# A change to a kernel

A Trainium2 kernel in Tile for eight cores. Each change is traced through the code before it is run; then its result is given, and at the end why.

## The inputs

From the reference program:

~~~python
D_MODEL = 1024
BATCH = 1
SEQ = 256
DEPTH = 1
DEC_BATCH = 1
DEC_SEQ = 512
PAST_LEN = 128
HEAD_DIM = 64
N_HEADS_A = D_MODEL // (2 * HEAD_DIM)
N_HEADS_B = D_MODEL // (2 * HEAD_DIM)
N_KV_B = 2
GQA_GROUP = N_HEADS_B // N_KV_B
WIDTH_A = N_HEADS_A * HEAD_DIM
WIDTH_B = N_HEADS_B * HEAD_DIM
MIX_WIDTH = WIDTH_A + WIDTH_B
KV_WIDTH_B = N_KV_B * HEAD_DIM
IN_COLS = 3 * WIDTH_A + WIDTH_B + 2 * KV_WIDTH_B
DILATED_BRANCHES = ((128, 1), (512, 4), (2048, 16))
WINDOW_B = 128
BLOCK_B = 128
ROPE_THETA = 500000.0
ROPE_DIM = HEAD_DIM // 4
D_FF = 4 * D_MODEL
EPS = 1e-6
NEG_BIG = -1e30
kernel_name = "hymba_dilated_swa_encoder"
_drawn_inputs = setup_float32
def setup_float32(seed: int = 0) -> dict:
    key = jax.random.key(0)
    ks = jax.random.split(key, 16)
    f32 = jnp.float32
    def gain(k, n):
        return 1.0 + 0.01 * jax.random.normal(k, (DEPTH, n), f32)
    return {
        "x_prompt": jax.random.normal(ks[0], (BATCH, SEQ, D_MODEL), f32),
        "x_sample": jax.random.normal(ks[1], (DEC_BATCH, DEC_SEQ, D_MODEL), f32),
        "norm_attn": gain(ks[2], D_MODEL),
        "w_in": jax.random.normal(ks[3], (DEPTH, D_MODEL, IN_COLS), f32) * D_MODEL ** -0.5,
        "q_norm_a": gain(ks[4], HEAD_DIM),
        "k_norm_a": gain(ks[5], HEAD_DIM),
        "q_norm_b": gain(ks[6], HEAD_DIM),
        "k_norm_b": gain(ks[7], HEAD_DIM),
        "sink_b": 0.5 * jax.random.normal(ks[8], (DEPTH, N_HEADS_B), f32),
        "out_norm_a": gain(ks[9], WIDTH_A),
        "out_norm_b": gain(ks[10], WIDTH_B),
        "w_o": jax.random.normal(ks[11], (DEPTH, MIX_WIDTH, D_MODEL), f32) * MIX_WIDTH ** -0.5,
        "norm_mlp": gain(ks[12], D_MODEL),
        "w_up": jax.random.normal(ks[13], (DEPTH, D_MODEL, D_FF), f32) * D_MODEL ** -0.5,
        "w_down": jax.random.normal(ks[14], (DEPTH, D_FF, D_MODEL), f32) * D_FF ** -0.5,
    }
def setup_float32(seed=0):
    import zlib
    import numpy as np
    out = dict(_drawn_inputs(seed))
    spreads = {}
    factors = {'norm_attn': 4.259,
     'q_norm_a': 8.0,
     'k_norm_a': 8.0,
     'q_norm_b': 8.0,
     'k_norm_b': 8.0,
     'sink_b': 8.0,
     'out_norm_a': 8.0,
     'out_norm_b': 8.0,
     'norm_mlp': 7.547}
    for name, (base, spread) in spreads.items():
        noise = np.random.default_rng([zlib.crc32(name.encode()), seed]).standard_normal(out[name].shape)
        drawn = base * np.exp(spread * noise) if base else spread * noise
        out[name] = __import__('jax').numpy.asarray(drawn.astype(out[name].dtype))
    for name, factor in factors.items():
        out[name] = (out[name] * factor).astype(out[name].dtype)
    return out
def setup_inputs():
    return {k: jnp.asarray(v).astype(jnp.bfloat16) for k, v in setup_float32(0).items()}
~~~

## The kernel

This version passes the check below.

~~~python
import numpy as np
from concourse import bass, mybir
from concourse.replica_groups import get_cc_xor_peer_info
F32, F16, BF16, I32 = mybir.dt.float32, mybir.dt.float16, mybir.dt.bfloat16, mybir.dt.uint32
ACTF = mybir.ActivationFunctionType
ALU = mybir.AluOpType
AX = mybir.AxisListType
ENG = mybir.EngineType
EPS = 1e-6
NEG = -30000.0
ARMS = 128
def input_shard_spec():
    return {
        "w_o": (None, None, "hbm"),
        "w_up": (None, None, "hbm"),
        "w_down": (None, None, "hbm"),
    }
def _tables():
    r = np.arange(128)[:, None]
    c = np.arange(128)[None, :]
    ma = np.zeros((128, 7, 128), np.float32)
    for p in range(7):
        d = np.abs(128 * (3 - p) + r - c)
        n = (d <= 64).astype(int) + ((d % 4 == 0) & (d <= 256)) + (d % 16 == 0)
        ma[:, p] = np.where(n > 0, np.log(np.maximum(n, 1)), NEG)
    mb = np.zeros((128, 3, 128), np.float32)
    for p in range(3):
        d = np.abs(128 * (1 - p) + r - c)
        mb[:, p] = np.where(d <= 128, 0.0, NEG)
    ident = np.eye(128, dtype=np.float32)
    consts = np.concatenate([ident, ma.reshape(128, -1), mb.reshape(128, -1)], axis=1).astype(np.float16)
    inv = 500000.0 ** (-np.arange(8, dtype=np.float32) * 2.0 / 16)
    ang = np.arange(512, dtype=np.float32)[:, None] * inv[None, :].astype(np.float32)
    cos = np.concatenate([np.cos(ang), np.cos(ang)], axis=1)
    sin = np.concatenate([np.sin(ang), -np.sin(ang)], axis=1)
    cs = np.stack([cos, sin], axis=1).reshape(4, 128, 2, 16).transpose(1, 0, 2, 3)
    return consts, np.ascontiguousarray(cs.reshape(128, 128), dtype=np.float32)
def kernel(tc, ins, outs):
    nc = tc.nc
    V, S, P, G, Y = nc.vector, nc.scalar, nc.tensor, nc.gpsimd, nc.sync
    ds = bass.ds
    consts_np, cs_np = _tables()
    consts_d = nc.inline_tensor(consts_np, name="consts16")
    cs_d = nc.inline_tensor(cs_np, name="ropetab")
    pid = Y.partition_id()
    par = Y.snap(pid % 2)
    grp = Y.snap(pid // 2)
    kvg = Y.snap(pid // 4)
    groups = [list(range(8))]
    def peer(arm, x):
        return get_cc_xor_peer_info(arm.logical, x, node_id_4=arm.node_id_4)
    def incs(arm, r, q):
        i = get_cc_xor_peer_info(arm.logical - r + q, r ^ q, node_id_4=arm.node_id_4)
        return bin(i.peer_dma_mask).count("1")
    def send(cc, p, dst, src, sem):
        cc.remote_dma(dst, src, remote_sem=sem, pid=p.peer_pid, routing_id=p.peer_routing_id, dma_engine_mask=p.peer_dma_mask)
    with tc.sbuf_pool(name="sb", bufs=1) as sb, tc.sbuf_pool(name="wk", bufs=3) as wk, tc.manual_schedule(), \
            tc.psum_pool(name="psY", bufs=1) as psY:
        def T(shape, dt, name):
            return sb.tile(shape, dt, name=name)
        xs = T([128, 6, 1024], BF16, "xs")
        xT = T([128, 8, 768], BF16, "xT")
        I16 = T([128, 128], F16, "I16")
        ibf = T([128, 128], BF16, "ibf")
        zz = T([128, 512], BF16, "zz")
        one1 = T([1, 128], BF16, "one1")
        rows = T([8, 128], BF16, "rows")
        rows2 = T([16, 128], BF16, "rows2")
        gat = T([128, 8], BF16, "gat")
        cols = T([128, 16], F32, "cols")
        vec = T([1, 4, 64], BF16, "vec")
        snk = T([128, 1], BF16, "snk")
        nsnk = T([128, 1], F32, "nsnk")
        wraw = T([128, 8, 6, 64], BF16, "wraw")
        win = T([128, 8, 384], F16, "win")
        msk = T([128, 1280], F16, "msk")
        MA, MB = msk[:, 0:896], msk[:, 896:1280]
        csab = T([128, 4, 2, 16], F32, "csab")
        rt = T([128, 4, 4, 2, 16], F32, "rt")
        gb = T([128, 4, 64], F32, "gb")
        gcol = T([128, 1], F32, "gcol")
        gk = T([128, 1], F32, "gk")
        qT = T([128, 2, 768], F16, "qT")
        kT = T([128, 768], F16, "kT")
        va = T([128, 6, 2, 64], F16, "va")
        smB = [T([128, 385], F32, "smB%d" % i) for i in range(3)]
        wo = T([128, 8, 512], BF16, "wo")
        wup = T([128, 8, 2048], BF16, "wup")
        wdn = T([128, 32, 512], BF16, "wdn")
        mixd = T([128, 768], F16, "mixd")
        mrp = T([128, 8, 64], F16, "mrp")
        mrs = T([128, 8, 128], F16, "mrs")
        xrp = T([128, 4, 64], BF16, "xrp")
        xrs = T([128, 4, 128], BF16, "xrs")
        x1p_o = T([128, 4, 64], BF16, "x1p_o")
        x1s_o = T([128, 4, 128], BF16, "x1s_o")
        x1p_r = T([128, 4, 64], BF16, "x1p_r")
        x1s_r = T([128, 4, 128], BF16, "x1s_r")
        xgp = T([128, 8, 64], BF16, "xgp")
        xgs = T([128, 8, 128], BF16, "xgs")
        x1sq = T([128, 192], BF16, "x1sq")
        u2 = [T([128, 16, 64], BF16, "u2_p"), T([128, 16, 128], BF16, "u2_s")]
        u2r = [T([128, 16, 64], BF16, "u2r_p"), T([128, 16, 128], BF16, "u2r_s")]
        outp = T([64, 512], BF16, "outp")
        outs_ = T([128, 512], BF16, "outs_")
        blkd = T([128, 128], BF16, "blkd")
        dum = T([128, 1], F32, "dum")
        epsc = T([128, 1], F32, "epsc")
        onesb = T([128, 128], BF16, "onesb")
        msqp = T([128, 8, 64], BF16, "msqp")
        msqs = T([128, 8, 128], BF16, "msqs")
        mxp = T([128, 8, 64], F16, "mxp")
        mxs = T([128, 8, 128], F16, "mxs")
        rsp = T([128, 64], F16, "rsp")
        mgp = T([128, 8, 64], F16, "mgp")
        mgs = T([128, 8, 128], F16, "mgs")
        rss = T([128, 128], F16, "rss")
        ybA = psY.tile([128, 512], F32, name="ybA")
        xp = ins["x_prompt"][0].rearrange("(a p) d -> p a d", p=128)
        xsm = ins["x_sample"][0].rearrange("(a p) d -> p a d", p=128)
        wi = ins["w_in"][0].rearrange("(k p) c -> p k c", p=128)
        V.memset(zz[:], 0.0)
        V.memset(dum[:], 1.0)
        V.memset(epsc[:], EPS)
        V.memset(one1[:], 1.0)
        S.dma_start(out=xs[:, 0], in_=xp[:, 0])
        S.dma_start(out=I16[:], in_=consts_d[:, 0:128])
        S.dma_start(out=rows[:], in_=ins["norm_attn"][0].rearrange("(k p) -> k p", p=128))
        for kh in range(2):
            ks = slice(4 * kh, 4 * kh + 4)
            if kh == 0:
                for b in range(4):
                    Y.dma_start(out=wraw[:, :, b], in_=wi[:, :, ds(pid * 64 + 512 * b, 64)])
                for b in range(2):
                    Y.dma_start(out=wraw[:, :, 4 + b], in_=wi[:, :, ds(kvg * 64 + 2048 + 128 * b, 64)])
        Y.dma_start(out=xs[:, 1], in_=xp[:, 1])
        Y.dma_start(out=xs[:, 2], in_=xsm[:, 0])
        Y.dma_start(out=csab[:], in_=cs_d[:, :].rearrange("p (a b c) -> p a b c", a=4, b=2))
        Y.dma_start(out=xs[:, 3], in_=xsm[:, 1])
        Y.dma_start(out=xs[:, 4:6], in_=xsm[:, 2:4])
        Y.dma_start(out=msk[:], in_=consts_d[:, 128:1408])
        Y.dma_start(out=snk[:], in_=ins["sink_b"][:, ds(pid, 1)].broadcast_to([128, 1]))
        Y.dma_start(out=rows2[0:4], in_=ins["norm_mlp"][0, ds(par * 512, 512)].rearrange("(k p) -> k p", p=128))
        Y.dma_start(out=rows2[4:8], in_=ins["norm_mlp"][0, ds(512 - par * 512, 512)].rearrange("(k p) -> k p", p=128))
        Y.dma_start(out=rows2[8:16, 0:64], in_=ins["out_norm_a"][0].rearrange("(k p) -> k p", p=64))
        Y.dma_start(out=rows2[8:16, 64:128], in_=ins["out_norm_b"][0].rearrange("(k p) -> k p", p=64))
        for i, n in enumerate(["q_norm_a", "q_norm_b", "k_norm_a", "k_norm_b"]):
            G.dma_start(out=vec[:, i], in_=ins[n][:, :])
        wov = ins["w_o"][0].rearrange("(h k p) c -> h p k c", h=2, p=64)
        Y.dma_start(out=wo[0:64], in_=wov[0])
        Y.dma_start(out=wo[64:128], in_=wov[1])
        def load_up(q):
            r0 = (par * 512 if q < 4 else 512 - par * 512) + 128 * (q % 4)
            G.memset(wup[0:1, q, 0:1], 0.0)
            Y.dma_start(out=wup[:, q], in_=ins["w_up"][0, ds(r0, 128), :])
        def load_dn(q):
            G.memset(wdn[0:1, 4 * q, 0:1], 0.0)
            r0 = (par * 2048 if q < 4 else 2048 - par * 2048) + 512 * (q % 4)
            Y.dma_start(out=wdn[:, 4 * q:4 * q + 4], in_=ins["w_down"][0, ds(r0, 512), :].rearrange("(k p) c -> p k c", p=128))
        S.preload_act_table_set("natural_log_exp_and_others")
        S.activation(dum[:], dum[:], ACTF.Exp)
        G.memset(qT[:], 0.0)
        G.memset(blkd[:], 0.0)
        G.memset(blkd[0:64, 0:64], 1.0)
        G.memset(blkd[64:128, 64:128], 1.0)
        G.memset(onesb[:], 1.0)
        psA_cm = tc.psum_pool(name="psA", bufs=2)
        ps = psA_cm.__enter__()
        def warm(n):
            for _ in range(n):
                P.matmul(ybA[:], zz[:, 0:128], zz[:], start=True, stop=True)
        V.tensor_copy(ibf[:], I16[:])
        sst = {}
        hts = {}
        def stL(t):
            tp = ps.tile([128, 8, 128], BF16, name="tp", tag="tp")
            for k in range(8):
                P.transpose(tp[:, k], xs[:, t, 128 * k:128 * k + 128], ibf[:])
            V.tensor_copy(xT[:, :, 128 * t:128 * t + 128], tp[:])
        def stSq(t):
            jx = wk.tile([128, 1024], BF16, name="jx", bufs=2)
            ms = wk.tile([128, 1], F32, name="ms", bufs=4)
            ln = wk.tile([128, 5], F32, name="ln", bufs=4)
            ex = wk.tile([128, 1], F32, name="ex", bufs=4)
            S.activation(jx[:], xs[:, t], ACTF.Square, accum_out=ms[:])
            G.tensor_scalar(ex[:], ms[:], EPS / 1024, EPS * EPS, ALU.mult, ALU.add)
            S.activation(ln[:, 4:5], ms[:], ACTF.Ln, bias=epsc[:], scale=1.0 / 1024)
            sst[t] = {"ln": ln, "ex": ex}
        def stM1(t, groups=((0, 384),)):
            h = ps.tile([128, 512], F32, name="h", tag="hs", bufs=3)
            for c0, c1 in groups:
                for k in range(8):
                    P.matmul(h[:, c0:c1], xT[:, k, 128 * t:128 * t + 128], win[:, k, c0:c1], start=k == 0, stop=k == 7)
            hts[t] = h
        def stH(t):
            h4 = hts[t][:, 0:384].rearrange("p (a b d) -> p a b d", a=2, b=3)
            hsq = wk.tile([128, 2, 2, 64], F32, name="hsq", bufs=2)
            S.activation(hsq[:], h4[:, :, 0:2], ACTF.Square)
            sst[t].update(h4=h4, hsq=hsq)
        def stRd(t):
            sq4 = wk.tile([128, 4], F32, name="sq4")
            V.tensor_reduce(sq4[:], sst[t]["hsq"][:].rearrange("p a b d -> p (a b) d"), AX.X, ALU.add)
            sst[t]["sq4"] = sq4
        def stLE(t):
            d = sst[t]
            rs = wk.tile([128, 5], F32, name="rs")
            S.activation(d["ln"][:, 0:4], d["sq4"][:], ACTF.Ln, bias=d["ex"][:], scale=1.0 / 64)
            S.activation(rs[:], d["ln"][:], ACTF.Exp, scale=-0.5)
            d["rs"] = rs
        def stHr(t):
            d = sst[t]
            pt = t if t < 2 else t - 2
            hr = wk.tile([128, 2, 2, 64], F16, name="hr")
            rs4 = d["rs"][:, 0:4].rearrange("p (a b) -> p a b", a=2).unsqueeze(3).broadcast_to([128, 2, 2, 64])
            V.tensor_tensor(hr[:].rearrange("p b h d -> p h b d"), d["h4"][:, :, 0:2], rs4, ALU.mult)
            S.activation(va[:, t], d["h4"][:, :, 2], ACTF.Copy, scale=d["rs"][:, 4:5])
            hv = hr[:].rearrange("p b h d -> p (b h) d")
            pr = wk.tile([128, 4, 2, 16], F32, name="pr", bufs=2)
            G.tensor_tensor(pr[:], hv[:, :, 0:16].unsqueeze(2).broadcast_to([128, 4, 2, 16]), rt[:, pt], ALU.mult)
            G.tensor_tensor(hv[:, :, 0:8], pr[:, :, 0, 0:8], pr[:, :, 1, 8:16], ALU.add)
            G.tensor_tensor(hv[:, :, 8:16], pr[:, :, 0, 8:16], pr[:, :, 1, 0:8], ALU.add)
            d["hr"] = hr
        def stT(t):
            qk = ps.tile([128, 2, 128], F16, name="qk", tag="o", bufs=2)
            for b in range(2):
                P.transpose(qk[:, b], sst[t]["hr"][:, b].rearrange("p h d -> p (h d)"), I16[:])
            sst[t]["qk"] = qk
        def stG(t):
            qk = sst[t]["qk"]
            sl = slice(128 * t, 128 * t + 128)
            V.tensor_scalar(qT[0:64, 0, sl], qk[0:64, 0], gcol[0:64], None, ALU.mult)
            V.tensor_scalar(qT[64:128, 1, sl], qk[64:128, 0], gcol[64:128], None, ALU.mult)
            V.tensor_copy(kT[:, sl], qk[:, 1])
        units = [(0, hb, i) for i in range(2) for hb in range(2)] + [(1, hb, i) for i in range(4) for hb in range(2)]
        ust = {}
        def geo(u):
            seq, hb, i = units[u]
            t0, n = (0, 2) if seq == 0 else (2, 4)
            js = list(range(n)) if hb == 0 else [j for j in range(n) if abs(i - j) <= 1]
            return seq, hb, i, t0, js, 128 * len(js)
        def stS(u):
            seq, hb, i, t0, js, w = geo(u)
            s = ps.tile([128, 512], F32, name="s", tag="hs", bufs=3)
            qs = slice(128 * (t0 + i), 128 * (t0 + i) + 128)
            P.matmul(s[:, 0:w], qT[:, hb, qs], kT[:, 128 * (t0 + js[0]):128 * (t0 + js[-1]) + 128], start=True, stop=True)
            ust[u] = {"s": s}
        def stR(u):
            seq, hb, i, t0, js, w = geo(u)
            s = ust[u]["s"]
            mk, mid = (MA, 3) if hb == 0 else (MB, 1)
            p0 = mid - i + js[0]
            nm = wk.tile([128, 1], F32, name="nm", bufs=4)
            if hb == 0:
                sm = wk.tile([128, 512], F32, name="sm", bufs=2)
                V.tensor_tensor_reduce(sm[:, 0:w], s[:, 0:w], mk[:, 128 * p0:128 * p0 + w], -1.0, 60000.0, ALU.add, ALU.min, nm[:])
                ust[u].update(nm=nm, sm=sm[:, 0:w], lo=1)
            else:
                sm = smB[(u // 2) % 3]
                V.tensor_tensor_reduce(sm[:, 1:1 + w], s[:, 0:w], mk[:, 128 * p0:128 * p0 + w], -1.0, nsnk[:], ALU.add, ALU.min, nm[:])
                ust[u].update(nm=nm, sm=sm[:, 0:1 + w], lo=0)
        def stE(u):
            seq, hb, i, t0, js, w = geo(u)
            l = wk.tile([128, 1], F32, name="l", bufs=4)
            pe = wk.tile([128, 514], F16, name="pe")
            S.activation(pe[:, ust[u]["lo"]:1 + w], ust[u]["sm"], ACTF.Exp, bias=ust[u]["nm"][:], scale=-1.0, accum_out=l[:])
            ust[u].update(l=l, pe=pe)
        def stN(u):
            rl = wk.tile([128, 1], F32, name="rl", bufs=4)
            V.reciprocal(rl[:], ust[u]["l"][:])
            ust[u]["rl"] = rl
        def stX(u):
            seq, hb, i, t0, js, w = geo(u)
            pT = ps.tile([128, 512], F16, name="pT", tag="tp")
            pe = ust[u]["pe"]
            for x in range(len(js)):
                P.transpose(pT[:, 128 * x:128 * x + 128], pe[:, 1 + 128 * x:129 + 128 * x], I16[:])
            ust[u]["pT"] = pT
        def stC(u):
            seq, hb, i, t0, js, w = geo(u)
            pts = wk.tile([128, 512], F16, name="pts")
            V.tensor_copy(pts[:, 0:w], ust[u]["pT"][:, 0:w])
            ust[u]["pts"] = pts
        def stP(u):
            seq, hb, i, t0, js, w = geo(u)
            pts = ust[u]["pts"]
            if hb == 0:
                ust[u]["o"] = ps.tile([128, 2, 64], F32, name="o", tag="o", bufs=2)
                ust[u]["om"] = wk.tile([128, 2, 64], F16, name="om", bufs=2)
            else:
                ust[u]["o"], ust[u]["om"] = ust[u - 1]["o"], ust[u - 1]["om"]
            o = ust[u]["o"]
            for x, j in enumerate(js):
                P.matmul(
                    o[:, hb], pts[:, 128 * x:128 * x + 128], va[:, t0 + j, hb],
                    start=x == 0, stop=x == len(js) - 1,
                )
        def stO(u):
            seq, hb, i, t0, js, w = geo(u)
            S.activation(ust[u]["om"][:, hb], ust[u]["o"][:, hb], ACTF.Copy, scale=ust[u]["rl"][:])
        def stMT(u):
            seq, hb, i, t0, js, w = geo(u)
            mt = ps.tile([128, 128], F16, name="mt", tag="o", bufs=2)
            P.transpose(mt[:], ust[u]["om"][:].rearrange("p a b -> p (a b)"), I16[:])
            S.copy(mixd[:, 128 * (t0 + i):128 * (t0 + i) + 128], mt[:])
        def send_prompt():
            for arm in tc.SwitchCoreId([ENG.Pool], n=ARMS):
                r = arm.logical % 8
                for d in range(8):
                    q = (r + d) % 8
                    send(cc, peer(arm, r ^ q), mrp[:, r], mixd[:, 64 * (q // 2):64 * (q // 2) + 64], sems[0])
        def send_sample(i):
            for arm in tc.SwitchCoreId([ENG.Pool], n=ARMS):
                r = arm.logical % 8
                for q in (2 * i, 2 * i + 1):
                    send(cc, peer(arm, r ^ q), mrs[:, r], mixd[:, 256 + 128 * i:384 + 128 * i], sems[1])
        def wait_all(sem, dst):
            for arm in tc.SwitchCoreId([ENG.Pool], n=ARMS):
                r = arm.logical % 8
                cc.wait_inc(sem, sum(incs(arm, r, q) for q in range(8)), acquire=[dst])
        def send_pair(dst, src, sem):
            for arm in tc.SwitchCoreId([ENG.Pool], n=ARMS):
                send(cc, peer(arm, 1), dst, src, sem)
        def norm(n, msq, dst):
            nst = ps.tile([128, 128], F32, name="nst", tag="o", bufs=2)
            for c in range(8):
                P.matmul(nst[:, 0:n], blkd[:], msq[:, c], start=c == 0, stop=c == 7)
            nl = wk.tile([128, 128], F32, name="nl", bufs=2)
            S.activation(nl[:, 0:n], nst[:, 0:n], ACTF.Ln, bias=epsc[:], scale=1.0 / 512)
            S.activation(dst[:], nl[:, 0:n], ACTF.Exp, scale=-0.5)
        def setup0():
            ct = ps.tile([128, 8], BF16, name="ct", tag="o", bufs=2)
            P.transpose(ct[:], rows[:], ibf[0:8, 0:8])
            V.tensor_copy(gat[:], ct[:])
        def setup0b():
            pv = ps.tile([128, 512], F32, name="pv", tag="o", bufs=2)
            P.matmul(pv[:, 0:256], one1[:], vec[:].rearrange("p a b -> p (a b)"), start=True, stop=True)
            P.matmul(pv[:, 256:257], vec[:, 0:2].rearrange("p a b -> p (a b)"), one1[:, 0:1], start=True, stop=True)
            P.matmul(pv[:, 257:258], vec[:, 2:4].rearrange("p a b -> p (a b)"), one1[:, 0:1], start=True, stop=True)
            S.copy(gb[:].rearrange("p a b -> p (a b)"), pv[:, 0:256])
            S.copy(gk[:], pv[:, 257:258])
            V.tensor_scalar(gcol[:], pv[:, 256:257], gk[:], 0.125, ALU.mult, ALU.mult)
            for h in range(2):
                V.memset(gcol[64 * h:64 * h + 16], 0.125)
        def setup_rt(i):
            G.tensor_tensor(
                rt[:, i], gb[:, :, 0:16].unsqueeze(2).broadcast_to([128, 4, 2, 16]),
                csab[:, i].unsqueeze(1).broadcast_to([128, 4, 2, 16]), ALU.mult,
            )
        def setup1():
            ct = ps.tile([128, 16], BF16, name="ct2", tag="o", bufs=2)
            P.transpose(ct[:], rows2[:], ibf[0:16, 0:16])
            V.tensor_copy(cols[:], ct[:])
            V.tensor_scalar(nsnk[:], snk[:], -1.0, None, ALU.mult)
            for b in range(3):
                V.tensor_scalar(smB[b][:, 0:1], snk[:], -1.0, None, ALU.mult)
        warm(6)
        setup0()
        def scale_win(b):
            V.tensor_tensor(
                win[:, :, 64 * b:64 * b + 64], wraw[:, :, b], gat[:].unsqueeze(2).broadcast_to([128, 8, 64]), ALU.mult
            )
        stSq(0)
        scale_win(0)
        stL(0)
        for b in range(1, 6):
            scale_win(b)
        warm(11)
        setup0b()
        setup_rt(0)
        setup_rt(1)
        warm(2)
        stM1(0, ((0, 320), (320, 384)))
        stL(1)
        upq = {1: [0], 2: [1, 2], 3: [3], 4: [4], 5: [5, 6], 6: [7]}
        NU = len(units)
        for k in range(1, 6):
            if k >= 3:
                stG(k - 3)
            stH(k - 1)
            stRd(k - 1)
            if k + 1 < 6:
                stL(k + 1)
            stSq(k)
            stLE(k - 1)
            stHr(k - 1)
            if k == 1:
                setup_rt(2)
                setup_rt(3)
            for q in upq.get(k, []):
                load_up(q)
            stM1(k)
            if k >= 2:
                stT(k - 2)
            if k == 4:
                setup1()
            if k == 5:
                stS(0)
                stS(1)
        cc_cm = tc.collective(
            replica_groups=groups, shared_outs=[mrp[:], mrs[:], x1p_r[:], x1s_r[:], u2r[0][:], u2r[1][:], xs[:]], sems=13
        )
        cc = cc_cm.__enter__()
        sems = cc.sems
        NZ = 3
        plan = {9: 0, 11: 1, 13: 2, 14: 3}
        gml = cols[:, 0:8]
        gmlp = gml[:, 0:4].unsqueeze(2).broadcast_to([128, 4, 64])
        zp = []
        stH(5)
        stR(0)
        stRd(5)
        stE(0)
        stG(3)
        stLE(5)
        stHr(5)
        load_up(7)
        stT(4)
        stX(0)
        stR(1)
        stC(0)
        stN(0)
        stE(1)
        stS(2)
        stP(0)
        stG(4)
        stX(1)
        stO(0)
        stR(2)
        stC(1)
        stN(1)
        stE(2)
        stS(3)
        stT(5)
        stP(1)
        stG(5)
        stO(1)
        Y.dma_start(out=xrp[:], in_=xT[:, ds(par * 4, 4), ds(grp * 64, 64)])
        Y.dma_start(out=xrs[:], in_=xT[:, ds(par * 4, 4), ds(grp * 128 + 256, 128)])
        stR(3)
        stS(4)
        for u in range(3, NU + 3):
            if u - 1 < NU:
                stX(u - 1)
            if u + 2 < NU:
                stS(u + 2)
            if u >= 4 and u - 2 < NU:
                stP(u - 2)
            if u < NU:
                stE(u)
            if u + 1 < NU:
                stR(u + 1)
            if u - 1 < NU:
                stC(u - 1)
                stN(u - 1)
            if u >= 4 and u - 2 < NU:
                stO(u - 2)
            if u >= 4 and u % 2 == 0:
                stMT(u - 3)
                if u == 6:
                    send_prompt()
                if u >= 8:
                    send_sample((u - 8) // 2)
            elif u == 3:
                pass
            if u in plan:
                load_dn(plan[u])
            if u == 8:
                wait_all(sems[0], mrp[:])
                G.tensor_tensor(mgp[:], mrp[:], cols[:, 8:16].unsqueeze(2).broadcast_to([128, 8, 64]), ALU.mult)
            if u == 10:
                V.tensor_tensor(msqp[:], mrp[:], mrp[:], ALU.mult)
            if u == 11:
                norm(64, msqp, rsp)
            if u == 12:
                V.tensor_tensor(mxp[:], mgp[:], rsp[:].unsqueeze(1).broadcast_to([128, 8, 64]), ALU.mult)
        ybB = ps.tile([128, 512], F32, name="ybB", tag="o", bufs=2)
        yp = ybB[:, 256:512].rearrange("p (m t) -> p m t", m=4)
        ysh = [ybA[:, 0:256].rearrange("p (m t) -> p m t", m=2), ybB[:, 0:256].rearrange("p (m t) -> p m t", m=2)]
        P.matmul(ybB[:, 256:512], ibf[:], xrp[:].rearrange("p m t -> p (m t)"), start=True, stop=False)
        for m in range(4):
            for c in range(8):
                P.matmul(yp[:, m], wo[:, c, 128 * m:128 * m + 128], mxp[:, c], start=False, stop=m == 3 and c == 7)
        V.tensor_copy(x1p_o[:], yp)
        V.tensor_tensor(xgp[:, 0:4], x1p_o[:], gmlp, ALU.mult)
        wait_all(sems[1], mrs[:])
        S.activation(msqs[:, 4:8], mrs[:, 4:8], ACTF.Square)
        V.tensor_tensor(msqs[:, 0:4], mrs[:, 0:4], mrs[:, 0:4], ALU.mult)
        for c in range(8):
            V.tensor_scalar(mgs[:, c], mrs[:, c], cols[:, 8 + c:9 + c], None, ALU.mult)
        send_pair(x1p_r[:], x1p_o[:], sems[2])
        xrsf = xrs[:].rearrange("p m t -> p (m t)")
        P.matmul(ybA[:, 0:256], ibf[:], xrsf[:, 0:256], start=True, stop=False)
        P.matmul(ybB[:, 0:256], ibf[:], xrsf[:, 256:512], start=True, stop=False)
        norm(128, msqs, rss)
        for h in range(2):
            zp.append(ps.tile([128, 512], F32, name="zp", tag="hs", bufs=3))
            P.matmul(zp[h][:], zz[:, 0:128], zz[:], start=True, stop=False)
        def up_p(h, half, m0=0, m1=8):
            for mm in range(m0, m1):
                m = 8 * h + mm
                for k in range(4 * half, 4 * half + 4):
                    P.matmul(
                        zp[h][:, 64 * mm:64 * mm + 64], wup[:, k, 128 * m:128 * m + 128], xgp[:, k],
                        start=False, stop=half == 1 and mm == 7 and k == 7,
                    )
        up_p(0, 0, 0, 4)
        up_p(0, 0, 4, 8)
        up_p(1, 0)
        load_dn(4)
        load_dn(5)
        cc.wait_inc(sems[2], 16, acquire=[x1p_r[:]])
        V.tensor_tensor(xgp[:, 4:8], x1p_r[:], gml[:, 4:8].unsqueeze(2).broadcast_to([128, 4, 64]), ALU.mult)
        up_p(0, 1)
        for c2 in range(4):
            c0 = 2 * c2
            V.tensor_tensor(mxs[:, c0:c0 + 2], mgs[:, c0:c0 + 2], rss[:].unsqueeze(1).broadcast_to([128, 2, 128]), ALU.mult)
            for c in (c0, c0 + 1):
                for m in range(4):
                    last = m % 2 == 1 and c == 7
                    P.matmul(ysh[m // 2][:, m % 2], wo[:, c, 128 * m:128 * m + 128], mxs[:, c], start=False, stop=last)
        up_p(1, 1)
        for h in range(2):
            q = 1 - h
            S.copy(x1s_o[:, 2 * h:2 * h + 2], ysh[h])
            V.tensor_tensor(
                xgs[:, 2 * q:2 * q + 2], ysh[q], gml[:, 2 * q:2 * q + 2].unsqueeze(2).broadcast_to([128, 2, 128]), ALU.mult
            )
        send_pair(x1s_r[:], x1s_o[:], sems[3])
        cc.wait_inc(sems[3], 16, acquire=[x1s_r[:]])
        zs = {}
        ztags = [("tp", 2), ("tp", 2), ("hs", 3), ("hs", 3), ("hs", 3)]
        zn = [0]
        def ztile():
            tag, nb = ztags[zn[0] % 5]
            zn[0] += 1
            return ps.tile([128, 128], F32, name="z", tag=tag, bufs=nb)
        def up_half(m, half):
            if half == 0:
                zs[m] = ztile()
            for k in range(4 * half, 4 * half + 4):
                P.matmul(zs[m][:], wup[:, k, 128 * m:128 * m + 128], xgs[:, k], start=k == 0, stop=k == 7)
        for m in range(NZ):
            up_half(m, 0)
        for k in range(4):
            V.tensor_scalar(xgs[:, 4 + k], x1s_r[:, k], gml[:, 4 + k:5 + k], None, ALU.mult)
        for h in range(2):
            rl = wk.tile([128, 512], F32, name="relp", bufs=2)
            S.activation(rl[:], zp[h][:], ACTF.Relu)
            V.tensor_tensor(u2[0][:, 8 * h:8 * h + 8].rearrange("p m t -> p (m t)"), zp[h][:], rl[:], ALU.mult)
        load_dn(6)
        load_dn(7)
        sqp = [T([128, 4, 64], F32, "sqp%d" % i) for i in range(2)]
        sqs = [T([128, 4, 128], F32, "sqs%d" % i) for i in range(2)]
        sqjobs = []
        for sq, own, oth in ((sqp, x1p_o, x1p_r), (sqs, x1s_o, x1s_r)):
            sqjobs += [
                (sq[0][:], own[:], own[:], ALU.mult),
                (sq[1][:], oth[:], oth[:], ALU.mult),
                (sq[0][:], sq[0][:], sq[1][:], ALU.add),
                (sq[1][:, 0:2], sq[0][:, 0:2], sq[0][:, 2:4], ALU.add),
                (x1sq[:, 0:64] if sq is sqp else x1sq[:, 64:192], sq[1][:, 0], sq[1][:, 1], ALU.add),
            ]
        send_pair(u2r[0][:], u2[0][:], sems[12])
        for m in range(16):
            if m >= NZ:
                up_half(m, 0)
            up_half(m, 1)
            rl = wk.tile([128, 128], F32, name="rel")
            S.activation(rl[:], zs[m][:], ACTF.Relu)
            V.tensor_tensor(u2[1][:, m], zs[m][:], rl[:], ALU.mult)
            if 1 <= m <= 10:
                G.tensor_tensor(*sqjobs[m - 1])
            if m % 4 == 3:
                c = m // 4
                send_pair(u2r[1][:, 4 * c:4 * c + 4], u2[1][:, 4 * c:4 * c + 4], sems[4 + c])
        cc.wait_inc(sems[12], 16, acquire=[u2r[0][:]])
        for c in range(4):
            cc.wait_inc(sems[4 + c], 16, acquire=[u2r[1][:, 4 * c:4 * c + 4]])
        ss2 = ps.tile([128, 512], F32, name="ss2", tag="o", bufs=2)
        r2a = T([128, 192], F32, "r2a")
        r2 = T([128, 192], F32, "r2")
        yd = {}
        def dn(m, part, ks):
            if (m, part) not in yd:
                yd[m, part] = ztile()[:, 0:128 if part else 64]
            for k in ks:
                src = u2[part][:, k] if k < 16 else u2r[part][:, k - 16]
                P.matmul(yd[m, part], wdn[:, k, 128 * m:128 * m + 128], src, start=k == 0, stop=k == 31)
        op = outs[0][0].rearrange("(t p) (a c) -> p t a c", p=128, a=2)
        os = outs[1][0].rearrange("(t p) (a c) -> p t a c", p=128, a=2)
        fv = xs[:].rearrange("p t (a c) -> p t a c", a=2)
        def fin_a(m, part):
            n = 128 if part else 64
            t1 = wk.tile([128, 128], F32, name="t1")
            ob = wk.tile([128, 128], BF16, name="ob")
            V.tensor_tensor(t1[:, 0:n], yd[m, part], r2[:, 64:192] if part else r2[:, 0:64], ALU.mult)
            V.tensor_tensor(ob[:, 0:n], t1[:, 0:n], x1s_o[:, m] if part else x1p_o[:, m], ALU.add)
            return ob
        def fin_b(m, part, ob):
            n = 128 if part else 64
            tr = ps.tile([128, 128], BF16, name="tr", tag="o", bufs=2)
            P.transpose(tr[0:n], ob[:, 0:n], ibf[:])
            (S.copy if m % 2 else V.tensor_copy)((outs_ if part else outp)[:, 128 * m:128 * m + 128], tr[0:n])
        def fin_send(h, part):
            fs = slice(256 * h, 256 * h + 256)
            sem = sems[8 + 2 * part + h]
            for arm in tc.SwitchCoreId([ENG.Pool], n=ARMS):
                r = arm.logical % 8
                c0 = 512 * (r % 2) + 256 * h
                g = r // 2
                if part:
                    send(cc, peer(arm, r), xs[:, 2 + g, c0:c0 + 256], outs_[:, fs], sem)
                else:
                    send(cc, peer(arm, r), xs[64 * (g % 2):64 * (g % 2) + 64, g // 2, c0:c0 + 256], outp[:, fs], sem)
                if r == 0:
                    cc.wait_inc(sem, sum(incs(arm, 0, q) for q in range(8)), acquire=[xs[:]])
            for a in range(2):
                e = S if a and h == 1 and not part else Y
                if part:
                    e.dma_start(out=os[:, :, a, fs], in_=fv[:, 2:6, a, fs])
                else:
                    e.dma_start(out=op[:, :, a, fs], in_=fv[:, 0:2, a, fs])
        lo, hi = range(0, 16), range(16, 32)
        dn(0, 1, lo)
        dn(1, 1, lo)
        dn(0, 1, range(16, 24))
        P.matmul(ss2[:, 0:192], onesb[:], x1sq[:], start=True, stop=True)
        S.activation(r2a[:], ss2[:, 0:192], ACTF.Ln, bias=epsc[:], scale=1.0 / 1024)
        S.activation(r2[:], r2a[:], ACTF.Exp, scale=-1.0)
        dn(0, 1, range(24, 32))
        dn(1, 1, hi)
        seq = [(m, 1) for m in range(4)] + [(m, 0) for m in range(4)]
        ob0 = fin_a(0, 1)
        ob1 = fin_a(1, 1)
        pend = [((0, 1), ob0), ((1, 1), ob1)]
        for m, part in seq[2:]:
            nk = 20 if part else 26
            dn(m, part, range(0, nk))
            for (pm, pp), ob in pend:
                fin_b(pm, pp, ob)
                if pm % 2:
                    fin_send(pm // 2, pp)
            dn(m, part, range(nk, 32))
            pend = [((m, part), fin_a(m, part))]
        for (pm, pp), ob in pend:
            fin_b(pm, pp, ob)
            fin_send(pm // 2, pp)
        cc_cm.__exit__(None, None, None)
        psA_cm.__exit__(None, None, None)
~~~

## The check

Each version is built for the chip and then run in the instruction-level simulator with its race detector on. The run must end, and the outputs must be finite and agree with the reference within bounds. A version can fail by a data race, a semaphore race, a deadlock, NaN or inf, wrong values, a read of memory that it has not written, or a refusal by the build. The simulator fills memory that was never written with NaN and refuses most reads of bytes that still belong to an earlier tile. Tile gives a tile its slot at its first write; tiles of one tag take their slots in the order in which the code first writes them, while other ready work may be reordered; a deadlock over slots is found when the kernel is built. The race detector takes semaphore waits and drains, with what follows from them, as order. Queue order serves between TensorE's matmuls and transposes, except in the row-tile case below; on another engine it does not order a compute instruction's write after an earlier compute instruction's read, whatever the distance. It also counts as data races, when nothing orders them, two engines on one PSUM bank and 32-partition quadrant, reads included; two matmuls from different row tiles of one tiling mode into one bank and quadrant; and two Pool instructions in which different Q7 cores both read or both write the same 16 partitions, the cores being counted from each operand's start partition. A wait on an engine's compute instruction covers its earlier compute instructions. Most reads of SBUF or PSUM bytes last written under another tensor's name are refused, padding included.

## Change 1, to the kernel above

~~~diff
--- before.py
+++ after.py
@@ -98,7 +98,10 @@
         x1s_r = T([128, 4, 128], BF16, "x1s_r")
         xgp = T([128, 8, 64], BF16, "xgp")
         xgs = T([128, 8, 128], BF16, "xgs")
-        x1sq = T([128, 192], BF16, "x1sq")
+        x1q = T([128, 2, 4, 192], BF16, "x1q")
+        x1h = T([128, 4, 192], BF16, "x1h")
+        gat_p = [T([128, 2, 2, 256], BF16, "gat_p%d" % i) for i in range(2)]
+        gat_s = [T([128, 4, 2, 256], BF16, "gat_s%d" % i) for i in range(2)]
         u2 = [T([128, 16, 64], BF16, "u2_p"), T([128, 16, 128], BF16, "u2_s")]
         u2r = [T([128, 16, 64], BF16, "u2r_p"), T([128, 16, 128], BF16, "u2r_s")]
         outp = T([64, 512], BF16, "outp")
@@ -153,10 +156,11 @@
             r0 = (par * 512 if q < 4 else 512 - par * 512) + 128 * (q % 4)
             G.memset(wup[0:1, q, 0:1], 0.0)
             Y.dma_start(out=wup[:, q], in_=ins["w_up"][0, ds(r0, 128), :])
-        def load_dn(q):
-            G.memset(wdn[0:1, 4 * q, 0:1], 0.0)
-            r0 = (par * 2048 if q < 4 else 2048 - par * 2048) + 512 * (q % 4)
-            Y.dma_start(out=wdn[:, 4 * q:4 * q + 4], in_=ins["w_down"][0, ds(r0, 512), :].rearrange("(k p) c -> p k c", p=128))
+        def load_dn(*qs):
+            for q in qs:
+                G.memset(wdn[0:1, 2 * q, 0:1], 0.0)
+                r0 = (par * 2048 if q < 8 else 2048 - par * 2048) + 256 * (q % 8)
+                Y.dma_start(out=wdn[:, 2 * q:2 * q + 2], in_=ins["w_down"][0, ds(r0, 256), :].rearrange("(k p) c -> p k c", p=128))
         S.preload_act_table_set("natural_log_exp_and_others")
         S.activation(dum[:], dum[:], ACTF.Exp)
         G.memset(qT[:], 0.0)
@@ -178,7 +182,7 @@
                 P.transpose(tp[:, k], xs[:, t, 128 * k:128 * k + 128], ibf[:])
             V.tensor_copy(xT[:, :, 128 * t:128 * t + 128], tp[:])
         def stSq(t):
-            jx = wk.tile([128, 1024], BF16, name="jx", bufs=2)
+            jx = wk.tile([128, 1024], BF16, name="jx", bufs=1)
             ms = wk.tile([128, 1], F32, name="ms", bufs=4)
             ln = wk.tile([128, 5], F32, name="ln", bufs=4)
             ex = wk.tile([128, 1], F32, name="ex", bufs=4)
@@ -365,11 +369,11 @@
         for b in range(1, 6):
             scale_win(b)
         warm(11)
+        stM1(0, ((0, 320), (320, 384)))
         setup0b()
         setup_rt(0)
         setup_rt(1)
-        warm(2)
-        stM1(0, ((0, 320), (320, 384)))
+        stSq(1)
         stL(1)
         upq = {1: [0], 2: [1, 2], 3: [3], 4: [4], 5: [5, 6], 6: [7]}
         NU = len(units)
@@ -380,7 +384,8 @@
             stRd(k - 1)
             if k + 1 < 6:
                 stL(k + 1)
-            stSq(k)
+            if k + 1 < 6:
+                stSq(k + 1)
             stLE(k - 1)
             stHr(k - 1)
             if k == 1:
@@ -388,56 +393,64 @@
                 setup_rt(3)
             for q in upq.get(k, []):
                 load_up(q)
+            if k == 5:
+                stT(3)
+                stS(0)
             stM1(k)
-            if k >= 2:
+            if 2 <= k < 5:
                 stT(k - 2)
             if k == 4:
                 setup1()
-            if k == 5:
-                stS(0)
-                stS(1)
+            if k < 5:
+                G.memset((gat_p + gat_s)[k - 1][:], 0.0)
         cc_cm = tc.collective(
-            replica_groups=groups, shared_outs=[mrp[:], mrs[:], x1p_r[:], x1s_r[:], u2r[0][:], u2r[1][:], xs[:]], sems=13
+            replica_groups=groups, shared_outs=[mrp[:], mrs[:], x1p_r[:], x1s_r[:], u2r[0][:], u2r[1][:], *[g[:] for g in gat_p + gat_s]], sems=13
         )
         cc = cc_cm.__enter__()
         sems = cc.sems
         NZ = 3
-        plan = {9: 0, 11: 1, 13: 2, 14: 3}
+        plan = {6: 0, 8: 1, 10: 2, 12: 3}
         gml = cols[:, 0:8]
         gmlp = gml[:, 0:4].unsqueeze(2).broadcast_to([128, 4, 64])
         zp = []
+        stG(3)
+        stR(0)
         stH(5)
-        stR(0)
+        stE(0)
         stRd(5)
-        stE(0)
-        stG(3)
+        stS(1)
+        stR(1)
         stLE(5)
+        stT(4)
+        stE(1)
+        stG(4)
+        stX(0)
         stHr(5)
         load_up(7)
-        stT(4)
-        stX(0)
-        stR(1)
         stC(0)
         stN(0)
-        stE(1)
         stS(2)
+        stR(2)
+        stX(1)
         stP(0)
-        stG(4)
-        stX(1)
-        stO(0)
-        stR(2)
         stC(1)
         stN(1)
         stE(2)
-        stS(3)
+        stO(0)
         stT(5)
-        stP(1)
         stG(5)
-        stO(1)
         Y.dma_start(out=xrp[:], in_=xT[:, ds(par * 4, 4), ds(grp * 64, 64)])
         Y.dma_start(out=xrs[:], in_=xT[:, ds(par * 4, 4), ds(grp * 128 + 256, 128)])
+        stP(1)
+        stS(3)
         stR(3)
+        stO(1)
         stS(4)
+        yp = ybA[:, 256:512].rearrange("p (m t) -> p m t", m=4)
+        def wo_prompt(m0, m1):
+            for m in range(m0, m1):
+                for c in range(8):
+                    P.matmul(yp[:, m], wo[:, c, 128 * m:128 * m + 128], mxp[:, c], start=False, stop=m == 3 and c == 7)
         for u in range(3, NU + 3):
             if u - 1 < NU:
                 stX(u - 1)
@@ -460,38 +473,24 @@
                     send_prompt()
                 if u >= 8:
                     send_sample((u - 8) // 2)
-            elif u == 3:
-                pass
             if u in plan:
                 load_dn(plan[u])
-            if u == 8:
+            if u == 7:
                 wait_all(sems[0], mrp[:])
+                G.tensor_tensor(msqp[:], mrp[:], mrp[:], ALU.mult)
                 G.tensor_tensor(mgp[:], mrp[:], cols[:, 8:16].unsqueeze(2).broadcast_to([128, 8, 64]), ALU.mult)
+            if u == 9:
+                norm(64, msqp, rsp)
             if u == 10:
-                V.tensor_tensor(msqp[:], mrp[:], mrp[:], ALU.mult)
+                G.tensor_tensor(mxp[:], mgp[:], rsp[:].unsqueeze(1).broadcast_to([128, 8, 64]), ALU.mult)
             if u == 11:
-                norm(64, msqp, rsp)
+                P.matmul(ybA[:, 256:512], ibf[:], xrp[:].rearrange("p m t -> p (m t)"), start=True, stop=False)
             if u == 12:
-                V.tensor_tensor(mxp[:], mgp[:], rsp[:].unsqueeze(1).broadcast_to([128, 8, 64]), ALU.mult)
-        ybB = ps.tile([128, 512], F32, name="ybB", tag="o", bufs=2)
-        yp = ybB[:, 256:512].rearrange("p (m t) -> p m t", m=4)
-        ysh = [ybA[:, 0:256].rearrange("p (m t) -> p m t", m=2), ybB[:, 0:256].rearrange("p (m t) -> p m t", m=2)]
-        P.matmul(ybB[:, 256:512], ibf[:], xrp[:].rearrange("p m t -> p (m t)"), start=True, stop=False)
-        for m in range(4):
-            for c in range(8):
-                P.matmul(yp[:, m], wo[:, c, 128 * m:128 * m + 128], mxp[:, c], start=False, stop=m == 3 and c == 7)
-        V.tensor_copy(x1p_o[:], yp)
-        V.tensor_tensor(xgp[:, 0:4], x1p_o[:], gmlp, ALU.mult)
-        wait_all(sems[1], mrs[:])
-        S.activation(msqs[:, 4:8], mrs[:, 4:8], ACTF.Square)
-        V.tensor_tensor(msqs[:, 0:4], mrs[:, 0:4], mrs[:, 0:4], ALU.mult)
-        for c in range(8):
-            V.tensor_scalar(mgs[:, c], mrs[:, c], cols[:, 8 + c:9 + c], None, ALU.mult)
-        send_pair(x1p_r[:], x1p_o[:], sems[2])
-        xrsf = xrs[:].rearrange("p m t -> p (m t)")
-        P.matmul(ybA[:, 0:256], ibf[:], xrsf[:, 0:256], start=True, stop=False)
-        P.matmul(ybB[:, 0:256], ibf[:], xrsf[:, 256:512], start=True, stop=False)
-        norm(128, msqs, rss)
+                wo_prompt(0, 4)
+                V.tensor_copy(x1p_o[:], yp)
+                V.tensor_tensor(xgp[:, 0:4], x1p_o[:], gmlp, ALU.mult)
+                send_pair(x1p_r[:], x1p_o[:], sems[2])
+        load_dn(4, 5)
         for h in range(2):
             zp.append(ps.tile([128, 512], F32, name="zp", tag="hs", bufs=3))
             P.matmul(zp[h][:], zz[:, 0:128], zz[:], start=True, stop=False)
@@ -503,76 +502,91 @@
                         zp[h][:, 64 * mm:64 * mm + 64], wup[:, k, 128 * m:128 * m + 128], xgp[:, k],
                         start=False, stop=half == 1 and mm == 7 and k == 7,
                     )
-        up_p(0, 0, 0, 4)
-        up_p(0, 0, 4, 8)
+        up_p(0, 0)
         up_p(1, 0)
-        load_dn(4)
-        load_dn(5)
+        zb = []
+        def zbank(tag, nb):
+            z = ps.tile([128, 512], F32, name="z", tag=tag, bufs=nb)
+            P.matmul(z[:], zz[:, 0:128], zz[:], start=True, stop=False)
+            zb.append(z)
+        zbank("tp", 2)
+        zbank("tp", 2)
         cc.wait_inc(sems[2], 16, acquire=[x1p_r[:]])
+        load_dn(6, 7)
         V.tensor_tensor(xgp[:, 4:8], x1p_r[:], gml[:, 4:8].unsqueeze(2).broadcast_to([128, 4, 64]), ALU.mult)
+        wait_all(sems[1], mrs[:])
+        load_dn(8, 9, 10, 11)
         up_p(0, 1)
-        for c2 in range(4):
-            c0 = 2 * c2
+        S.activation(msqs[:, 4:8], mrs[:, 4:8], ACTF.Square)
+        V.tensor_tensor(msqs[:, 0:4], mrs[:, 0:4], mrs[:, 0:4], ALU.mult)
+        for c in range(8):
+            V.tensor_scalar(mgs[:, c], mrs[:, c], cols[:, 8 + c:9 + c], None, ALU.mult)
+        norm(128, msqs, rss)
+        zbank("hs", 3)
+        ybB = ps.tile([128, 512], F32, name="ybB", tag="o", bufs=2)
+        ysh = [ybA[:, 0:256].rearrange("p (m t) -> p m t", m=2), ybB[:, 0:256].rearrange("p (m t) -> p m t", m=2)]
+        xrsf = xrs[:].rearrange("p m t -> p (m t)")
+        P.matmul(ybA[:, 0:256], ibf[:], xrsf[:, 0:256], start=True, stop=False)
+        P.matmul(ybB[:, 0:256], ibf[:], xrsf[:, 256:512], start=True, stop=False)
+        for c0 in (0, 2, 4, 6):
             V.tensor_tensor(mxs[:, c0:c0 + 2], mgs[:, c0:c0 + 2], rss[:].unsqueeze(1).broadcast_to([128, 2, 128]), ALU.mult)
-            for c in (c0, c0 + 1):
-                for m in range(4):
-                    last = m % 2 == 1 and c == 7
-                    P.matmul(ysh[m // 2][:, m % 2], wo[:, c, 128 * m:128 * m + 128], mxs[:, c], start=False, stop=last)
+        zbank("o", 2)
+        for c, ms_ in [(c, range(4)) for c in range(6)] + [(6, (0, 1)), (7, (0, 1)), (6, (2, 3)), (7, (2, 3))]:
+            for m in ms_:
+                P.matmul(
+                    ysh[m // 2][:, m % 2], wo[:, c, 128 * m:128 * m + 128], mxs[:, c], start=False, stop=m % 2 == 1 and c == 7
+                )
         up_p(1, 1)
+        S.copy(x1s_o[:, 0:2], ysh[0])
+        V.tensor_tensor(xgs[:, 2:4], ysh[1], gml[:, 2:4].unsqueeze(2).broadcast_to([128, 2, 128]), ALU.mult)
+        S.copy(x1s_o[:, 2:4], ysh[1])
+        V.tensor_tensor(xgs[:, 0:2], ysh[0], gml[:, 0:2].unsqueeze(2).broadcast_to([128, 2, 128]), ALU.mult)
+        send_pair(x1s_r[:], x1s_o[:], sems[3])
+        load_dn(12, 13)
+        cc.wait_inc(sems[3], 16, acquire=[x1s_r[:]])
+        load_dn(14, 15)
+        def up_half(m, ks, last=False):
+            for k in ks:
+                P.matmul(
+                    zb[m // 4][:, 128 * (m % 4):128 * (m % 4) + 128], wup[:, k, 128 * m:128 * m + 128], xgs[:, k],
+                    start=False, stop=last and m % 4 == 3 and k == ks[-1],
+                )
+        for m in range(16):
+            up_half(m, (2, 3, 0, 1))
         for h in range(2):
-            q = 1 - h
-            S.copy(x1s_o[:, 2 * h:2 * h + 2], ysh[h])
-            V.tensor_tensor(
-                xgs[:, 2 * q:2 * q + 2], ysh[q], gml[:, 2 * q:2 * q + 2].unsqueeze(2).broadcast_to([128, 2, 128]), ALU.mult
-            )
-        send_pair(x1s_r[:], x1s_o[:], sems[3])
-        cc.wait_inc(sems[3], 16, acquire=[x1s_r[:]])
-        zs = {}
-        ztags = [("tp", 2), ("tp", 2), ("hs", 3), ("hs", 3), ("hs", 3)]
+            rl = wk.tile([128, 512], F32, name="relp", bufs=2)
+            S.activation(rl[:], zp[h][:], ACTF.Relu)
+            V.tensor_tensor(u2[0][:, 8 * h:8 * h + 8].rearrange("p m t -> p (m t)"), zp[h][:], rl[:], ALU.mult)
+        send_pair(u2r[0][:], u2[0][:], sems[12])
+        for k in range(4):
+            V.tensor_scalar(xgs[:, 4 + k], x1s_r[:, k], gml[:, 4 + k:5 + k], None, ALU.mult)
+        sqj = [
+            lambda: (S.activation(x1q[:, 0, :, 0:64], x1p_o[:], ACTF.Square), S.activation(x1q[:, 1, :, 0:64], x1p_r[:], ACTF.Square)),
+            lambda: S.activation(x1q[:, 0, :, 64:192], x1s_o[:], ACTF.Square),
+            lambda: S.activation(x1q[:, 1, :, 64:192], x1s_r[:], ACTF.Square),
+            lambda: (
+                V.tensor_tensor(x1h[:], x1q[:, 0], x1q[:, 1], ALU.add),
+                V.tensor_tensor(x1h[:, 0:2], x1h[:, 0:2], x1h[:, 2:4], ALU.add),
+            ),
+        ]
+        for c in range(4):
+            for m in range(4 * c, 4 * c + 4):
+                up_half(m, (4, 5, 6, 7), True)
+            for hh in ((0, 512),) if c < 3 else ((0, 256), (256, 512)):
+                rl = wk.tile([128, 512], F32, name="relp", bufs=2)
+                sl = slice(*hh)
+                S.activation(rl[:, sl], zb[c][:, sl], ACTF.Relu)
+                V.tensor_tensor(
+                    u2[1][:, 4 * c:4 * c + 4].rearrange("p m t -> p (m t)")[:, sl], zb[c][:, sl], rl[:, sl], ALU.mult
+                )
+            sqj[c]()
+            send_pair(u2r[1][:, 4 * c:4 * c + 4], u2[1][:, 4 * c:4 * c + 4], sems[4 + c])
+        ztags = [("hs", 3), ("hs", 3), ("hs", 3), ("tp", 2), ("tp", 2)]
         zn = [0]
         def ztile():
             tag, nb = ztags[zn[0] % 5]
             zn[0] += 1
-            return ps.tile([128, 128], F32, name="z", tag=tag, bufs=nb)
-        def up_half(m, half):
-            if half == 0:
-                zs[m] = ztile()
-            for k in range(4 * half, 4 * half + 4):
-                P.matmul(zs[m][:], wup[:, k, 128 * m:128 * m + 128], xgs[:, k], start=k == 0, stop=k == 7)
-        for m in range(NZ):
-            up_half(m, 0)
-        for k in range(4):
-            V.tensor_scalar(xgs[:, 4 + k], x1s_r[:, k], gml[:, 4 + k:5 + k], None, ALU.mult)
-        for h in range(2):
-            rl = wk.tile([128, 512], F32, name="relp", bufs=2)
-            S.activation(rl[:], zp[h][:], ACTF.Relu)
-            V.tensor_tensor(u2[0][:, 8 * h:8 * h + 8].rearrange("p m t -> p (m t)"), zp[h][:], rl[:], ALU.mult)
-        load_dn(6)
-        load_dn(7)
-        sqp = [T([128, 4, 64], F32, "sqp%d" % i) for i in range(2)]
-        sqs = [T([128, 4, 128], F32, "sqs%d" % i) for i in range(2)]
-        sqjobs = []
-        for sq, own, oth in ((sqp, x1p_o, x1p_r), (sqs, x1s_o, x1s_r)):
-            sqjobs += [
-                (sq[0][:], own[:], own[:], ALU.mult),
-                (sq[1][:], oth[:], oth[:], ALU.mult),
-                (sq[0][:], sq[0][:], sq[1][:], ALU.add),
-                (sq[1][:, 0:2], sq[0][:, 0:2], sq[0][:, 2:4], ALU.add),
-                (x1sq[:, 0:64] if sq is sqp else x1sq[:, 64:192], sq[1][:, 0], sq[1][:, 1], ALU.add),
-            ]
-        send_pair(u2r[0][:], u2[0][:], sems[12])
-        for m in range(16):
-            if m >= NZ:
-                up_half(m, 0)
-            up_half(m, 1)
-            rl = wk.tile([128, 128], F32, name="rel")
-            S.activation(rl[:], zs[m][:], ACTF.Relu)
-            V.tensor_tensor(u2[1][:, m], zs[m][:], rl[:], ALU.mult)
-            if 1 <= m <= 10:
-                G.tensor_tensor(*sqjobs[m - 1])
-            if m % 4 == 3:
-                c = m // 4
-                send_pair(u2r[1][:, 4 * c:4 * c + 4], u2[1][:, 4 * c:4 * c + 4], sems[4 + c])
+            return ps.tile([128, 128], F32, name="yd", tag=tag, bufs=nb)
         cc.wait_inc(sems[12], 16, acquire=[u2r[0][:]])
         for c in range(4):
             cc.wait_inc(sems[4 + c], 16, acquire=[u2r[1][:, 4 * c:4 * c + 4]])
@@ -588,7 +602,6 @@
                 P.matmul(yd[m, part], wdn[:, k, 128 * m:128 * m + 128], src, start=k == 0, stop=k == 31)
         op = outs[0][0].rearrange("(t p) (a c) -> p t a c", p=128, a=2)
         os = outs[1][0].rearrange("(t p) (a c) -> p t a c", p=128, a=2)
-        fv = xs[:].rearrange("p t (a c) -> p t a c", a=2)
         def fin_a(m, part):
             n = 128 if part else 64
             t1 = wk.tile([128, 128], F32, name="t1")
@@ -604,38 +617,39 @@
         def fin_send(h, part):
             fs = slice(256 * h, 256 * h + 256)
             sem = sems[8 + 2 * part + h]
+            gt = (gat_s if part else gat_p)[h]
             for arm in tc.SwitchCoreId([ENG.Pool], n=ARMS):
                 r = arm.logical % 8
-                c0 = 512 * (r % 2) + 256 * h
                 g = r // 2
                 if part:
-                    send(cc, peer(arm, r), xs[:, 2 + g, c0:c0 + 256], outs_[:, fs], sem)
+                    send(cc, peer(arm, r), gt[:, g, r % 2], outs_[:, fs], sem)
                 else:
-                    send(cc, peer(arm, r), xs[64 * (g % 2):64 * (g % 2) + 64, g // 2, c0:c0 + 256], outp[:, fs], sem)
+                    send(cc, peer(arm, r), gt[64 * (g % 2):64 * (g % 2) + 64, g // 2, r % 2], outp[:, fs], sem)
                 if r == 0:
-                    cc.wait_inc(sem, sum(incs(arm, 0, q) for q in range(8)), acquire=[xs[:]])
+                    cc.wait_inc(sem, sum(incs(arm, 0, q) for q in range(8)), acquire=[gt[:]])
             for a in range(2):
                 e = S if a and h == 1 and not part else Y
-                if part:
-                    e.dma_start(out=os[:, :, a, fs], in_=fv[:, 2:6, a, fs])
-                else:
-                    e.dma_start(out=op[:, :, a, fs], in_=fv[:, 0:2, a, fs])
+                e.dma_start(out=(os if part else op)[:, :, a, fs], in_=gt[:, :, a])
         lo, hi = range(0, 16), range(16, 32)
-        dn(0, 1, lo)
-        dn(1, 1, lo)
-        dn(0, 1, range(16, 24))
-        P.matmul(ss2[:, 0:192], onesb[:], x1sq[:], start=True, stop=True)
+        dn(0, 1, range(0, 12))
+        dn(1, 1, range(0, 12))
+        dn(0, 1, range(12, 16))
+        dn(1, 1, range(12, 16))
+        for j in range(2):
+            P.matmul(ss2[:, 0:192], onesb[:], x1h[:, j], start=j == 0, stop=j == 1)
+        dn(2, 1, lo)
         S.activation(r2a[:], ss2[:, 0:192], ACTF.Ln, bias=epsc[:], scale=1.0 / 1024)
         S.activation(r2[:], r2a[:], ACTF.Exp, scale=-1.0)
-        dn(0, 1, range(24, 32))
+        dn(0, 1, hi)
         dn(1, 1, hi)
         seq = [(m, 1) for m in range(4)] + [(m, 0) for m in range(4)]
         ob0 = fin_a(0, 1)
         ob1 = fin_a(1, 1)
         pend = [((0, 1), ob0), ((1, 1), ob1)]
         for m, part in seq[2:]:
+            k0 = 16 if (m, part) == (2, 1) else 0
             nk = 20 if part else 26
-            dn(m, part, range(0, nk))
+            dn(m, part, range(k0, nk))
             for (pm, pp), ob in pend:
                 fin_b(pm, pp, ob)
                 if pm % 2:
~~~

### Trace

1. Hunks in order.
 - Tiles: `x1sq` goes; `x1q`, `x1h`, `gat_p`, `gat_s` arrive.
 - `load_dn(*qs)`: 16 half-size loads. `jx` drops to 1 buffer.
 - `stM1(0)` moves before `setup0b`, `warm(2)` goes, `stSq` runs one tile earlier.
 - k=5: `stT(3)`, `stS(0)` precede `stM1(5)`; Pool memsets of the gather tiles; `shared_outs` swaps `xs` for them.
 - Attention prologue reordered; `yp` moves to `ybA[:, 256:512]`; prompt work moves into the u loop, partly to Pool.
 - Sample up-projection in four banks `zb` (tags tp, tp, hs, o); `xgs`, `relp`, squares rewritten.
 - Down-projection: tags reordered, `ss2` from `x1h`, `dn(2,1,lo)` early; `fin_send` through the gather tiles.

2. Does SBUF still fit? Growth per partition: 3072 + 1536 + 4096 + 8192 = 16896. Removed: `x1sq` 384, one `jx` 2048, `sqp`/`sqs` 6144, `rel` 1536, together 10112. Net +6784. Full total with 32-byte padding: running through `xs` to `rows2` 26880; through `va` 52192; `smB` 56896; `wo`, `wup`, `wdn` 130624; through `xgs` 142912; `x1q`, `x1h` 147520; gathers 159808; `u2`, `u2r` 172096; through `rss` 184320; `r2a`, `r2` 185856. The wk pool: `jx` 2048, small statistics 384, `hsq` 2048, `sq4`/`rs` 192, `hr` 1536, `pr` 1024, `nm` 128, `sm` 4096, `l` 128, `pe` 3168, `rl` 128, `pts` 3072, `om` 512, `nl` 1024, `relp` 4096, `t1` 1536, `ob` 768 = 25888. Sum 211744. The Trainium skill's SBUF page gives about 208 KiB usable, 212992. It fits with about 1,100 bytes left; thin, but inside.

3. `load_dn`: q from the plan is 0 to 3, then 4,5; 6,7; 8 to 11; 12,13; 14,15. Each fills `wdn[:, 2*q:2*q + 2]`, so k 0 to 31 all get written. q=9: rows 2048 - par*2048 + 256 land in k=18,19, that is 128*(18-16)=256. Correct.

4. `stSq(k + 1)` for k=1..4 gives t=2..5, with 0 and 1 before the loop. `ln` and `ex` (4 buffers) have at most t=k-1, k, k+1 live. `sst[t]` exists before `stH(t)` updates it. The single `jx` is written only by ACT and never read, so its release is an earlier ACT instruction.

5. Tag hs, 3 slots: ... h4, s0, h5, s1, s2, s3, s4. s1 can take the slot of h4, released by `stHr(4)` at k=5. s2 can take that of s0, released by `stR(0)`; s3 that of s1, released by `stR(1)`; s4 that of h5, released by `stHr(5)`; each release precedes its taker in code. `stS(0)` reads `kT[0:256]`, written by `stG(0)` at k=3 and `stG(1)` at k=4. `stS(4)` reads 256:768 and follows `stG(5)`.

6. Tag o, 2 slots: qk2, ct2, qk3 (after `stG(2)`), qk4 (after `stG(3)`), o0 (after `stG(4)`), qk5, o2 at u=4 (after `stG(5)`), mt at u=4 (after `stO(1)`). At u=9 `nst` follows `stO(7)` and the copy of the u=8 `mt`; at u=10 o8 can take the slot that `stO(7)` freed, and the `mt` of `stMT(7)` needs `nst` read by the Ln, already issued at u=9. No cycle.

7. Tag tp and the wk tiles: `stX(2)` at u=3 needs pT0, released by `stC(0)`. `pe` of unit 3 needs `stX(0)`; `sm` of unit 4 needs `stE(0)`; the third `om` needs `stMT(1)` at u=4, before `stO(4)` at u=6. All earlier in code.

8. Pool work at u=7: `wait_all(sems[0], mrp[:])` follows `send_prompt()` of u=6 on every core, so no core waits before sending. `msqp`, `mgp` and, at u=10, `mxp` have SBUF operands only, all from partition 0, so each Q7 core keeps its 16 partitions. `rsp` is written by `norm` at u=9.

9. Does sharing `ybA` lose `yp`? u=11 starts columns 256:512; u=12 accumulates 32 matmuls; `V.tensor_copy(x1p_o[:], yp)` reads. Later `P.matmul(ybA[:, 0:256], ..., start=True` clears the bank's bits but not data, as the Trainium skill's PSUM page states, and no accumulation onto `yp` remains. The VectorE read is of the same tile and bank, so Tile serializes it against that write. `ysh` halves: bits for 0:256 are set by that first matmul, and every (m, c) pair appears once, c=7 of m=1 and m=3 last for their halves.

10. Up-projection banks: `zbank` starts a whole bank with zeros, so four column groups accumulate with `start=False` and no second clear. Slots: zp0, zp1, zb2 fill hs; zb0, zb1 fill tp; ybB and zb3 fill o, zb3 waiting for the `nst` of `norm(128)`, whose Ln precedes. K coverage is (2,3,0,1) then (4..7). `xgs[2:4]`, `xgs[0:2]` and `xgs[4:8]` are written before their reads.

11. Could ACT and VectorE collide in `zb[3]` in the split halves? ACT may want 256:512 while VectorE reads 0:256, one bank. Tile orders same-bank pairs of one tensor between two engines, so they run in turn. `rl[:, sl]` is read only where written.

12. Squares: `x1q[:, 0/1, :, 0:64]` and `64:192` are all written in c=0..2, with the remote halves acquired by `sems[2]` and `sems[3]`. c=3 adds into `x1h`; the matmuls sum j=0,1, giving the same total over eight 128-row blocks. bf16 rounding over 1024 terms is small, and the removed sum also ended in bf16.

13. Down-projection: yd(0,1), yd(1,1), yd(2,1) take hs from zp0, zp1, zb2, all read before; (3,1) and (0,0) take tp; (1,0) needs `fin_a(0,1)`, already issued. `ss2` takes ybB's slot, `tr` zb3's or later. For (2,1), k 0..15, then 16..19, then 20..31; start at 0 and stop at 31 once each.

14. Gather: `gt[:, g, r % 2]` is [128, 256], as is `outs_[:, fs]`; the prompt target is 64 partitions at 64*(g%2), t=g//2. `gt[:, :, a]` matches `os[:, :, a, fs]` as [128, 4, 256] and `op` as [128, 2, 256]. Core 0 waits on `sem` with `acquire=[gt[:]]`; each h has its own tile and semaphore. On other cores the DMA reads the Pool memset, indices 0..3 at k=1..4, so nothing is unwritten. The memset precedes the collective's entry, which lists the tiles; how entry orders peers' writes is not printed.

15. Nothing found fails. The riskiest items are the about 1,100 spare bytes (closed by the sum in step 2) and the two-slot o tag shared by `nst`, `ybB` and zb3 (closed by the Ln read in `norm`). The riskiest access is the remote write into `gt`, closed by the per-tile wait with `acquire=[gt[:]]`. A pass is the forecast.

Verdict before the run: it passes the check (chance of passing: 81 in 100).

### Result

The version passed the check.

## Why change 1 passed

A near version read memory that it had not written, or went out of bounds:

~~~text
concourse.bass_interp.WorkerFailure: Worker process crashed during simulation: 3 (exit code 1), 4 (exit code 1), 7 (exit code 1), 8 (exit code 1)
Worker 3 raised RuntimeError: Attempt to read data for sbuf tensor gat_s0_152 (id: 51) accessed memory that's uninitialized
(The other workers' errors are in this exception's `raised`, and on stderr.)
~~~

From that version to this one:

~~~diff
--- before.py
+++ after.py
@@ -402,4 +402,6 @@
             if k == 4:
                 setup1()
+            if k < 5:
+                G.memset((gat_p + gat_s)[k - 1][:], 0.0)
         cc_cm = tc.collective(
             replica_groups=groups, shared_outs=[mrp[:], mrs[:], x1p_r[:], x1s_r[:], u2r[0][:], u2r[1][:], *[g[:] for g in gat_p + gat_s]], sems=13
~~~

The deciding place is `fin_send`. `send(cc, peer(arm, r), ...)` always targets core 0, because core r XOR r is 0, and only the arm with `r == 0` announces a count on `gt`. The output DMA after the switch, `in_=gt[:, :, a]`, runs on all eight cores.

A dependent placed after the join of the arms waits for the largest count that any arm announced, and the join pads the arms that announced less up to it. Their DMA therefore proceeds with no peer data behind it, and reads whatever the core itself put in `gt`.

In the starting kernel that source was `xs`, already filled by the loads of `xp` and `xsm`, so every byte was written. The new `gat_p` and `gat_s` have no such writer, except `G.memset((gat_p + gat_s)[k - 1][:], 0.0)` under `if k < 5`, which covers indices 0 to 3 for k = 1 to 4.

The near version differs by those two lines alone, the `if` and the memset under it, and its run stopped on "sbuf tensor gat_s0_152" as "uninitialized". The message names no instruction, but the only reads of `gat_s[0]` in the code are the two output DMAs of `fin_send(0, 1)`, which is also the first `fin_send` in code order.

The rule, that most reads of never-written bytes, this DMA's among them, are refused, comes from the check and the message. Simulator only; a chip was not run.

The trace in hindsight. The forecast was right. Step 14 decided it: on cores other than 0 the DMA "reads the Pool memset, indices 0..3 at k=1..4, so nothing is unwritten", which is the line whose absence failed the near version. Step 2's sum was recounted: 211744 of about 212,800 bytes, about 1,100 left. Step 14 left open how entry to the collective orders peers' writes after the memset; the pass shows the detector found no race there. Step 15 ranks the wait with `acquire=[gt[:]]` as the closing line. That announcement stands only in the `r == 0` arm, so it closes core 0; the memset closes the other seven.

To carry over. When a gather moves from a buffer that inputs had already filled to a fresh tile, and all cores run the same output DMA though only one receives data, check that every other core writes the whole tile itself before that read.
